# A change to a kernel

A Trainium2 kernel in raw Bass. Each change is traced through the code before it is run; then its result is given, and at the end why.

## The inputs

From the reference program:

~~~python
D_MODEL = 1024
BATCH = 1
SEQ = 1024
DEPTH = 1
N_MIXERS = 2
N_HYENA_LAYERS = (DEPTH + N_MIXERS - 1) // N_MIXERS
N_NA_LAYERS = DEPTH // N_MIXERS
GRID_W = 64
RMS_EPS = 1e-6
HY_SHORT_CONV = 3
HY_EMB_DIM = 33
HY_N_BANDS = (HY_EMB_DIM - 1) // 2
HY_FILTER_WIDTH = 64
HY_FAST_DECAY_PCT = 0.3
HY_SLOW_DECAY_PCT = 1.5
HY_DECAY_TARGET = 1e-2
NA_HEADS = 16
NA_HEAD_DIM = D_MODEL // NA_HEADS
NA_KH = 8
NA_KW = 16
FFN_HIDDEN = -(-8 * D_MODEL // (3 * 256)) * 256
CTX_LEN = 256
GLA_HEADS = 4
GLA_DK = 128
GLA_DV = 256
GLA_KW = GLA_HEADS * GLA_DK
GLA_VW = GLA_HEADS * GLA_DV
GATE_RANK = 16
GATE_NORM = 16.0
CHUNK = 64
ROPE_BASE = 10000.0
POOL_WINDOWS = (2, 4, 8, 16)
POOL_GROUPS = 4
POOL_W = D_MODEL
POOL_GW = POOL_W // POOL_GROUPS
EPS = 1e-6
IN_SPLITS = (GLA_KW, GLA_KW, GLA_VW, GLA_VW, GATE_RANK, GATE_RANK, POOL_W, POOL_W, D_MODEL, D_MODEL)
D_IN = 2 * GLA_KW + 2 * GLA_VW + 2 * GATE_RANK + 2 * POOL_W + 2 * D_MODEL
_drawn_inputs = setup_inputs
def setup_inputs(seed=0):
    out = dict(first_inputs(seed))
    for name, value in second_inputs(seed + 1).items():
        if name != "x":
            out[name + "_2"] = value
    return out
def setup_inputs(seed=0):
    import zlib
    import numpy as np
    out = dict(_drawn_inputs(seed))
    spreads = {}
    factors = {'norm_mix': 2.866,
     'norm_ffn': 10.955,
     'norm_final': 7.892,
     'hy_b_in': 3.208,
     'hy_conv_b': 3.071,
     'hy_f_b1': 8.0,
     'hy_f_b2': 8.0,
     'hy_f_b3': 8.0,
     'hy_f_freq': 8.0,
     'hy_decay': 3.054,
     'b_mod_2': 4.713,
     'hy_b_out': 8.0,
     'ctx_2': 3.375,
     'gla_norm_g_2': 5.334,
     'pool_scale_2': 5.01}
    for name, (base, spread) in spreads.items():
        noise = np.random.default_rng([zlib.crc32(name.encode()), seed]).standard_normal(out[name].shape)
        drawn = base * np.exp(spread * noise) if base else spread * noise
        out[name] = __import__('jax').numpy.asarray(drawn.astype(out[name].dtype))
    for name, factor in factors.items():
        out[name] = (out[name] * factor).astype(out[name].dtype)
    return out
~~~

## The kernel

This version passes the check below. Parts that the changes do not touch are left out, as marked.

~~~python
from contextlib import ExitStack
import numpy as np
import concourse.bass as bass
from concourse import mybir
F32 = mybir.dt.float32
F32R = mybir.dt.float32r
ACT = mybir.ActivationFunctionType
ALU = mybir.AluOpType
ds = bass.ds
P = 128
D = 1024
T = 1024
KT = D // P
# ... lines 14 to 23 left out
N1, N2 = 128, 16
HALF = N1 // 2
GROUPS = 16
# ... lines 27 to 79 left out
        self.eng, self.sem, self.n, self.base = eng, sem, 0, 0
# ... lines 81 to 83 left out
    def wait(self, but=0):
# ... lines 85 to 93 left out
def program(nc, d, out):
    ctx = ExitStack()
    with ctx:
        base = -(-nc.sbuf_base // 64) * 64
        def at(name, shape, offset, dt=F32):
            return nc.alloc_sbuf_tensor_at(name, shape, dt, offset=offset)
        def sem(name):
            return ctx.enter_context(nc.semaphore(name))
# ... lines 102 to 107 left out
        RH = o_wl + 8192
        RA = RH + 65536
        RX = RA + 65536
        RT = RX + 32768
        assert o_small + 568 <= o_raw and RT + 18880 <= nc.sbuf_usable_end
        K = 1024
# ... lines 114 to 128 left out
        X = at("X", [P, KT, T], RX)
        TT = [at(f"T{i}", [P, T], RT + 4 * K * i) for i in range(4)]
        feat = at("feat", [66, T], RA + 32 * K)
        fa = at("fa", [P, T], RA + 36 * K)
        fu = at("fu", [P, T], RA + 40 * K)
        fh = at("fh", [P, T], RA + 44 * K)
# ... lines 135 to 141 stand in the diff
        dec = at("dec", [P, T], RX + 4 * K)
        hb = at("hb", [P, N2, HALF], RX + 8 * K)
        tap = [at(f"tap{u}", [P, T], RX + 12 * K + 4 * K * u) for u in range(2)]
        gsp = [at(f"gsp{u}", [P, T], RX + 20 * K + 4 * K * u) for u in range(2)]
        gacc = at("gacc", [P, T], RX + 28 * K)
        hbs = [at(f"hbs{u}", [P, N1], RT + 16896 + 512 * u) for u in range(2)]
        S = at("S", [P, KT, T], RA)
# ... lines 149 to 154 left out
        sn = [at(f"sn{u}", [P, KT, HALF], RH + 2 * K * u) for u in range(2)]
        st_ = [at(f"st{u}", [HALF, T], RH + 4 * K + 4 * K * u) for u in range(2)]
        sa = [at(f"sa{u}", [P, T], RH + 12 * K + 4 * K * u) for u in range(2)]
        kf = [at(f"kf{u}", [P, 5, P], RX + 2560 * u) for u in range(3)]
        bs = [at(f"bs{u}", [P, T], RX + 8 * K + 4 * K * u) for u in range(2)]
        bg = [at(f"bg{u}", [P, T], RX + 16 * K + 4 * K * u) for u in range(2)]
        ga = [at(f"ga{u}", [P, 512], RX + 24 * K + 2 * K * u) for u in range(2)]
        gb = [at(f"gb{u}", [P, 512], RX + 28 * K + 2 * K * u) for u in range(2)]
# ... lines 163 to 165 left out
        YB = at("YB", [P, N2, T], RH)
# ... lines 167 to 183 left out
        SIN = at("SIN", [P, T], RX)
        V = at("V", [P, NCH, DV], RX + 4 * K)
        VC = at("VC", [P, NCC, DV], RX + 12 * K)
        SR = [at("SRF", [P, NCH, DV], RX + 16 * K), at("SRB", [P, NCH, DV], RX + 24 * K)]
        SCO = TT[0:2]
        OE, SZA, SGA = [KD[0], KD[1]], BB, ROT
# ... lines 190 to 193 left out
        W_U = T + 2 * PAD
# ... lines 195 to 202 left out
        ps = [ctx.enter_context(nc.psum_tensor(f"ps{s}", [P, 2 * 512], F32)) for s in range(4)]
        def dram(name, shape):
            return nc.dram_tensor(name, shape, F32, kind="Internal").ap()
        g1 = dram("g1", [P, N2, T])
        s1 = dram("s1", [P, N2, T])
        xs = dram("xs", [D, T])
# ... lines 209 to 216 left out
        evac = [sem(f"evac{s}") for s in range(4)]
        act_chain, dve_chain = sem("act_chain"), sem("dve_chain")
        ended = {e: sem(f"ended_{e}") for e in ("pe", "act", "dve")}
        def slot(phase, u):
            return (J0[phase] + u) % 4
        def turn(phase, u, i=0, per=0):
            return (J0[phase] + u) // 4 + i * (per // 4)
        def barrier(eng, name, p):
            eng.drain().then_inc(ended[name], 1)
            for other in ("pe", "act", "dve"):
                if other != name:
                    eng.wait_ge(ended[other], p)
# ... lines 229 to 231 left out
        class NormSems:
            def __init__(self, tag, chain=True, split=True, tiles=True):
                self.sq, self.acc, self.r, self.rb = (sem(f"{x}_{tag}") for x in ("sq", "acc", "r", "rb"))
# ... lines 235 to 242 left out
        nf1 = NormSems("fin", chain=False, split=False)
        arg_made, sin_made, hb_zero = sem("arg_made"), sem("sin_made"), sem("hb_zero")
        hbs_made, decay_made, tap_sum = sem("hbs_made"), sem("decay_made"), sem("tap_sum")
        g1_out = [sem("g1_out0"), sem("g1_out1")]
        c_made, s_made = sem("c_made"), sem("s_made")
        sn_made = sem("sn_made")
        s1_out = [sem("s1_out0"), sem("s1_out1")]
        silu_c = sem("silu_c")
        mod_in = [sem(f"mod_in{m}") for m in range(4)]
        mod_used = sem("mod_used")
        spec_in = [sem("spec_in0"), sem("spec_in1")]
# ... lines 254 to 260 stand in the diff
        x_spilled, rot_in, cx_in = sem("x_spilled"), sem("rot_in"), sem("cx_in")
        gate_abs, gate_ln, wup_in = sem("gate_abs"), sem("gate_ln"), sem("wup_in")
        dif_made, exp_made, qk_made = sem("dif_made"), sem("exp_made"), sem("qk_made")
        kdc_made, colexp = sem("kdc_made"), sem("colexp")
# ... lines 265 to 279 left out
        def vcol(name, j=0):
            return vec[:, ds(VEC[name] + j, 1)]
# ... lines 282 to 291 left out
        def evac_at(h, u):
            return h * (HJ // 4) + (turn("heads", u) + 1)
        O_ORDER = (0, 4, 2, 3, 7, 6, 1, 5)
        STATE_JOBS = ((17, 0, range(0, 4)), (18, 1, range(4, NCH)), (19, 0, range(4, NCH - 1)), (20, 1, range(1, 4)))
        def heads_pe(pe, h, free, panel_mm):
            mm = nc.tensor.matmul
# ... lines 298 to 303 left out
            for u in range(2):
                begin(u)
                for c in range(2):
                    last = mm(p(u)[:, c * 512:(c + 1) * 512], wup_h[32 * u:32 * u + 16, :],
# ... lines 308 to 310 left out
            for u in range(2):
                last = mm(p(2)[:, u * 512:u * 512 + TC], wup_h[32 * u:32 * u + 16, :],
# ... lines 313 to 407 left out
        def heads_act(act, h, ch):
# ... lines 409 to 412 left out
            def copied(u, out_, in_, **kw):
                A_(out_, in_, ACT.Copy, **kw).then_inc(evac[slot("heads", u)], 1)
            for u, t in ((0, TT[0]), (1, TT[2])):
                act.wait_ge(aux_done, aux_at(h, u + 1))
                steady(act)
                A_(t[:, :], p(u)[:, :], ACT.Abs, bias=vcol(("b_gf", "b_gb")[u], h)).then_inc(gate_abs, 1)
# ... lines 419 to 494 left out
        def heads_dve(dve, h, ch):
# ... lines 496 to 506 left out
            V_.tensor_scalar(TT[1][:, :], p(0)[:, :], vcol("b_gf", h), 0.0, ALU.add, ALU.min).then_inc(ev(0), 1)
# ... lines 508 to 513 left out
            V_.tensor_scalar(TT[3][:, :], p(1)[:, :], vcol("b_gb", h), 0.0, ALU.add, ALU.min).then_inc(ev(1), 1)
# ... lines 515 to 648 left out
        def _(sp):
            for t, n in ((feat, "feat"), (fw1, "fw1")):
                sp.dma_start(t[:, :], d[n]).then_inc(feat_in, 16)
            def panel(n, s):
                sp.dma_start(wraw[:, s, :, :], d["panels"][ds(n, 1), :, :].rearrange("a p (k m) -> (a p) k m", k=8)
# ... lines 654 to 657 left out
            for k in range(4):
                sp.dma_start(X[:, 2 * k:2 * k + 2, :], xv[:, 2 * k:2 * k + 2, :]).then_inc(x_in[k], 16)
# ... lines 660 to 663 left out
            def panels(lo, hi):
                assert lo >= 2 and (hi - lo) % 2 == 0
                with sp.Fori(0, (hi - lo) // 2) as i:
                    for u in range(2):
                        n = lo + u + i * 2
                        sp.wait_ge(split_made, n - 1)
# ... lines 670 to 675 stand in the diff
                sp.dma_start(t[:, :], d[n]).then_inc(filt_in, 16)
# ... lines 677 to 683 stand in the diff
                    panel(i * 2 + (u + 6), u)
                    for j in range(2):
                        m = 2 * u + j
# ... lines 687 to 720 stand in the diff
            sp.dma_start(CX[:, :, :], d["ctxT"].rearrange("(k p) t -> p k t", p=P)).then_inc(cx_in, 16)
            panels(N0["up2"] + 2, N0["lrx"])
            sp.wait_ge(aux_done, A0["mix"] + 32)
            sp.dma_start(wup_h[:, :], d["wup"][:, 0:DK]).then_inc(wup_in, 16)
# ... lines 725 to 732 left out
            def head_stores(h):
                sp.wait_ge(aux_done, aux_at(h, 3))
                sp.dma_start(wup_h[:, :], d["wup"][:, ds(h * DK + DK, DK)]).then_inc(wup_in, 16)
                for e in range(2):
                    sp.wait_ge(on_made, h * 2 + (e + 1))
                    sp.dma_start(ond[ds(h * 2 + e, 1), :, :].rearrange("k p t -> (k p) t"), OE[e][:, :]
                                 ).then_inc(on_out[e], 16)
            for u in range(HP):
                sp.wait_ge(split_made, n + u - 1)
                panel(n + u, (n + u) % 2)
                if u == 2:
                    sp.wait_ge(nf1.h, KT)
                    sp.dma_start(xsv, X[:, :, :]).then_inc(x_spilled, 16)
# ... lines 746 to 754 left out
            panels(n, n + HP)
# ... lines 756 to 763 left out
            panels(n + 1, NPANELS)
# ... lines 765 to 792 left out
        def _(pe):
            mm = nc.tensor.matmul
# ... lines 795 to 808 left out
start=(q == 0 and w is whi and a == 0), stop=(q == nk - 1 and w is wlo))
# ... lines 810 to 827 left out
            def norm_spread(phase, n, r, width=T):
# ... lines 829 to 832 left out
                last.then_inc(n.rb, 1)
# ... lines 834 to 857 left out
            with pe.Fori(0, 2) as i:
                for q in range(4):
# ... lines 860 to 865 left out
                    for u in range(2):
                        p = begin(1 + u)
                        pe.wait_ge(hbs_made, g * 2 + (u + 1))
                        for c in range(2):
                            last = mm(p[:, c * 512:(c + 1) * 512], hbs[u][:, :], wtap[:, c * 512:(c + 1) * 512],
                                      start=True, stop=True)
                        last.then_inc(aux_done, 1)
                    for u in range(2):
                        p = begin(3 + u)
                        pe.wait_ge(evac[slot("mix", o + 1 + u)], turn("mix", o + 1 + u, i, 20) + 1)
                        for c in range(2):
                            last = mm(p[:, c * 512:(c + 1) * 512], cc("dft_g"), tap[u][:, c * 512:(c + 1) * 512],
                                      start=True, stop=True)
                        last.then_inc(aux_done, 1)
            with pe.Fori(0, N2 // 2) as i:
                for u in range(2):
                    free("sfwd", u, i, 4)
                    pe.wait_ge(sn_made, i * 2 + u + 1)
                    steady(pe)
                    for e in range(KT):
                        last = nc.tensor.transpose(ps[slot("sfwd", u)][0:HALF, e * P:(e + 1) * P], sn[u][:, e, :], ident)
                    last.then_inc(aux_done, 1)
                for u in range(2):
                    free("sfwd", 2 + u, i, 4)
                    pe.wait_ge(evac[slot("sfwd", u)], turn("sfwd", u, i, 4) + 1)
                    for c in range(2):
                        last = mm(ps[slot("sfwd", 2 + u)][:, c * 512:(c + 1) * 512], cc("dft_s", HALF),
                                  st_[u][:, c * 512:(c + 1) * 512], start=True, stop=True)
                    last.then_inc(aux_done, 1)
            free("tapnorm", 0)
            pe.wait_ge(tap_sum, N2)
            for e in range(KT):
# ... lines 898 to 904 stand in the diff
            def inverse(n):
                g, c = n // 2, n % 2
                if n >= 2:
                    pe.wait_ge(spec_ev, n - 1)
                for q, (m, src) in enumerate(((4, ya), (1, yb))):
# ... lines 910 to 932 stand in the diff
                free("inv", e)
                for m in range(N2):
                    last = mm(ps[slot("inv", e)][:, m * HALF:(m + 1) * HALF], YB[:, m, e * P:(e + 1) * P], cc("idft"),
                              start=True, stop=True)
# ... lines 937 to 956 left out
            norm_sums("normf", (TT[2], nf1, KT + 1), (TT[3], n3, KT + 1))
# ... lines 958 to 964 left out
            norm_spread("normf", nf1, nr[:, 0:8])
            free("lrx", 0)
            panel_mm(ps[slot("lrx", 0)], ws, H, T, 8, (n3.lo, 0)).then_inc(panel_done, 1)
            for q in ("lr", "lrx"):
                pe.wait_ge(evac[slot(q, 0)], turn(q, 0) + 1)
# ... lines 970 to 994 left out
        def _(act):
            A_ = nc.scalar.activation
            ch = Steps(act, act_chain)
            def square(n, src, k, ring=TT):
                act.wait_ge(n.acc, k + 1)
                A_(ring[k % 2][:, :], src, ACT.Square).then_inc(n.sq, 1)
# ... lines 1001 to 1004 left out
            def norm_hi(n, hi, shift=None, ring=TT):
                for k in range(KT):
                    act.wait_ge(n.h, k + 1)
                    if shift is None:
                        A_(hi(k), ring[k % 2][:, :], ACT.Copy).then_inc(n.hi, 1)
# ... lines 1010 to 1013 left out
            def gained_hi(n, src, dst, gain):
                A_(dst, src, ACT.Copy, scale=gain).then_inc(n.hi, 1)
            act.wait_ge(vec_in, 16)
            for k in range(KT):
                act.wait_ge(x_in[k // 2], 16)
                gained_hi(n1, X[:, k, :], H[:, 0, k, :], vcol("norm_mix", k))
                square(n1, X[:, k, :], k)
# ... lines 1021 to 1026 left out
            def middle(slot_, count, n, t, f):
                act.wait_ge(evac[slot_], count)
                steady(act)
                A_(t[:, :], zp[:, 1:T + 1], ACT.Identity, scale=vcol("cw1", f), bias=vcol("cb", f)).then_inc(c_made, 1)
            def first_z(phase, n, f):
                middle(slot(phase, 0), turn(phase, 0) + 1, n, (ca, cb_)[n % 2], f)
            sine(0)
            act.wait_ge(n1.rb, 1)
            A_(R1[:, :], ps[slot("norm1", 0)][:, :], ACT.Copy).then_inc(evac[slot("norm1", 0)], 1)
            act.wait_ge(filt_in, 80)
            ch.link(A_(dec[:, :], dec[:, :], ACT.Abs))
            for u in range(2):
                act.sem_inc(g1_out[u], 16)
# ... lines 1040 to 1045 left out
            A_(crep[:, :], crep[:, :], ACT.Silu).then_inc(silu_c, 1)
            first_z("zin2", 2, 9)
            first_z("zin3", 3, 17)
            with act.Fori(0, 3) as i:
                for u in range(4):
                    middle(slot("zin4", u), turn("zin4", u, i, 4) + 1, i * 4 + u, (ca, cb_)[u % 2],
                           i * 2 + (10 + 8 * (u % 2) + u // 2))
            def decays(n2, u):
                for r in (0, HALF):
                    i_ = A_(hbs[u][r:r + HALF, r:r + HALF], hb[r:r + HALF, ds(n2, 1), :].rearrange("p a b -> p (a b)"),
                            ACT.Copy)
                i_.then_inc(hbs_made, 1)
                A_(tap[u][:, :], dec[:, :], ACT.Exp, scale=cst[:, ds(n2 + CST["tneg"], 1)],
# ... lines 1059 to 1071 stand in the diff
                        act.wait_ge(g1_out[u], g * 16 + 16)
                        A_(gsp[u][:, :], ps[s][:, :], ACT.Copy).then_inc(evac[s], 1)
                        act.wait_ge(evac[s], turn("mix", o + 3 + u, i, 20) + 1)
                        act.dma_start(g1[:, ds(g * 2 + u, 1), :], gsp[u][:, :].unsqueeze(1)).then_inc(g1_out[u], 16)
                        if q not in tail:
                            act.wait_ge(tap_sum, g * 2 + (u + 1))
                            steady(act)
# ... lines 1079 to 1103 stand in the diff
                if n >= 2:
                    act.wait_ge(yb_in[c], 16 * (n // 2))
                A_(yi[c][:, :], ps[2 * c + 1][:, 512:1024], ACT.Copy).then_inc(spec_ev, 1)
                act.wait_ge(spec_ev, n + 1)
                act.dma_start(YB[8 * (n // 2):8 * (n // 2) + 8, :, 512 * c:512 * c + 512], yi[c][:, :]
                              ).then_inc(yb_in[c], 16)
            for n in range(2 * GROUPS):
# ... lines 1111 to 1113 left out
                act.wait_ge(spec_gm, 2 * n + 1)
                A_(ga[c][:, :], ps[2 * c][:, 512:1024], ACT.Copy).then_inc(spec_g, 1)
                act.wait_ge(spec_gm, 2 * n + 2)
                A_(gb[c][:, :], ps[2 * c + 1][:, 0:512], ACT.Copy).then_inc(spec_g, 1)
# ... lines 1118 to 1124 stand in the diff
            for e in range(KT):
                if e >= 2:
                    act.wait_ge(evac[slot("inv", e - 2)], turn("inv", e - 2) + 1)
                A_(TT[e % 2][:, :], S[:, e, :], ACT.Copy, scale=vcol("skip", e)).then_inc(skip_made, 1)
# ... lines 1129 to 1131 left out
            def residual_squares(ph, n, src, gain=None):
                with act.Fori(0, 2) as i:
                    for u in range(4):
                        e = i * 4 + u
                        x = src[:, ds(e, 1), :].rearrange("p a t -> p (a t)")
                        act.wait_ge(evac[slot(ph, u)], turn(ph, u, i, 4) + 1)
                        steady(act)
                        if gain is not None:
                            gained_hi(n, x, H[:, 0, ds(e, 1), :].rearrange("p a t -> p (a t)"), vcol(gain, e))
# ... lines 1141 to 1143 left out
            residual_squares("wout", n2, X, "norm_ffn")
            rsqrt(n2)
            act.wait_ge(n2.rb, 1)
            A_(TT[3][:, :], ps[slot("norm2", 0)][:, :], ACT.Copy).then_inc(evac[slot("norm2", 0)], 1)
            def ff_act(f, t, g, gturn):
# ... lines 1149 to 1153 left out
                A_(A[:, 0, ds(t, 1), :].rearrange("p a t -> p (a t)"), TT[2][:, :], ACT.Copy).then_inc(ff_hi, 1)
            ff_act(0, 0, slot("first", 0), turn("first", 0))
            ff_act(1, 1, slot("second", 1), turn("second", 1))
            f0 = 0
            for p, nf in enumerate(FPARTS):
# ... lines 1159 to 1163 left out
                for q, (ph, trips) in enumerate(UPS[p]):
                    t0 = 2 * q if p else 2
                    with act.Fori(0, trips) as i:
                        for u in range(2):
                            g = slot(ph, 2 * u)
                            ff_act(i * 2 + (f0 + t0 + u), i * 2 + (t0 + u), g, turn(ph, 2 * u, i, 4))
# ... lines 1170 to 1175 left out
            with act.Fori(0, 2) as i:
                for u in range(4):
                    e = i * 4 + u
                    act.wait_ge(evac[slot("down2", u)], turn("down2", u, i, 4) + 1)
                    act.wait_ge(nf1.acc, e + 1)
                    steady(act)
                    x = X[:, ds(e, 1), :].rearrange("p a t -> p (a t)")
                    A_(TT[0][:, :], x, ACT.Square).then_inc(nf1.sq, 1)
                    act.wait_ge(n3.acc, e + 1)
# ... lines 1185 to 1190 stand in the diff
            act.wait_ge(panel_done, N0["lrx"] + 1)
            A_(LRT[0:48, 0:T], ps[slot("lrx", 0)][0:48, :], ACT.Copy).then_inc(evac[slot("lrx", 0)], 1)
            for u in range(2):
                act.sem_inc(on_out[u], 16)
# ... lines 1195 to 1199 left out
            for q, t in enumerate(O_ORDER):
                if q == 2:
                    act.wait_ge(on_made, 2 * HEADS)
                if t >= KT - 2:
                    src = OE[t % 2]
                else:
                    src = TT[q % 4 if q < 4 else q - 6]
# ... lines 1207 to 1209 left out
                A_(A[:, 0, t, :], src[:, :], ACT.Copy).then_inc(za_hi, 1)
# ... lines 1211 to 1214 left out
                if q == 3:
                    for u in range(2):
                        act.wait_ge(ga_out[u], 16 * (HEADS + 1))
                    for k in range(4):
                        act.dma_start(X[:, 2 * k:2 * k + 2, :], gad[2 * k:2 * k + 2, :, :].rearrange("k p t -> p k t")
                                      ).then_inc(ga_in, 16)
            with act.Fori(0, 2) as i:
                for u in range(4):
                    e = i * 4 + u
                    act.wait_ge(ma_made, e + 1)
                    act.dma_start(mad[ds(e, 1), :, :].rearrange("k p t -> (k p) t"),
                                  X[:, ds(e, 1), :].rearrange("p a t -> p (a t)")).then_inc(ma_out, 16)
            act.wait_ge(pool_pad, 1)
            for g in range(4):
# ... lines 1229 to 1232 left out
                for u in range(2):
                    s = slot("pool", 6 * g + u)
                    act.wait_ge(panel_done, N0["pool"] + 4 * g + u + 1)
                    A_(up[u][:, PAD:PAD + T], ps[s][:, :], ACT.Copy).then_inc(evac[s], 1)
# ... lines 1237 to 1240 left out
                for m in range(2):
                    act.wait_ge(evac[slot("pool", 6 * g + 4 + m)], turn("pool", 6 * g + 4 + m) + 1)
                    A_(A[:, 0, 2 * g + m, :], TT[2 + m][:, :], ACT.Copy).then_inc(pb_hi, 1)
# ... lines 1244 to 1250 left out
            def ma_load(e, u):
                act.dma_start(TT[2 + u][:, :], mad[ds(e, 1), :, :].rearrange("k p t -> (k p) t")).then_inc(ma_in[u], 16)
            def merged_hi(e, u):
                act.wait_ge(mb_made, e + 1)
                steady(act)
                A_(H[:, 0, ds(e, 1), :].rearrange("p a t -> p (a t)"), TT[u][:, :], ACT.Copy).then_inc(m_hi, 1)
# ... lines 1257 to 1275 left out
        def _(dve):
# ... lines 1277 to 1291 left out
            def norm_rstd(n, phase, v, r, q):
                w = v.shape[1]
                dve.wait_ge(aux_done, A0[phase] + 1)
                V_.tensor_scalar(v, ps[slot(phase, 0)][:, 0:w], 1.0 / D, EPS, ALU.mult, ALU.add).then_inc(n.var, 1)
                newton(n, v, r, q)
            def norm_tiles(n, phase, src, gain, hi=None, lo=None, shift=None, ring=TT, width=T):
                r = ps[slot(phase, 0)][:, 0:width]
                def low(k):
                    dve.wait_ge(n.hi, k + 1)
                    t = ring[k % 2][:, :]
                    if shift is None:
                        i_ = V_.tensor_tensor(lo(k), t, hi(k).bitcast(F32), ALU.subtract)
                    else:
                        i_ = V_.scalar_tensor_tensor(out=lo(k), in0=t, scalar=shift(k), in1=hi(k).bitcast(F32),
                                                     op0=ALU.add, op1=ALU.subtract)
                    i_.then_inc(n.lo, 1)
                dve.wait_ge(n.rb, 1)
                for k in range(KT):
                    if k >= 2 and hi is not None:
                        dve.wait_ge(n.lo, k - 1)
                    V_.scalar_tensor_tensor(out=src(k) if hi is None else ring[k % 2][:, :], in0=src(k),
                                            scalar=gain(k), in1=r, op0=ALU.mult, op1=ALU.mult).then_inc(n.h, 1)
                    if k and hi is not None:
                        low(k - 1)
                dve.wait_ge(n.h, KT)
                dve.sem_inc(evac[slot(phase, 0)], 1)
                if hi is not None:
                    low(KT - 1)
# ... lines 1320 to 1323 left out
            def x_tile(k):
                return X[:, k, :]
            def argument(l):
# ... lines 1327 to 1333 left out
                dve.wait_ge(evac[s], turn(phase, u) + 1)
# ... lines 1335 to 1363 left out
            dve.wait_ge(evac[slot("norm1", 0)], turn("norm1", 0) + 1)
# ... lines 1365 to 1375 left out
            def s_conv(n, e, h):
                t = (ca, cb_)[h]
                conv(n, e + (8 + 8 * h), t[:, :], t[:, :])
                if h:
                    V_.tensor_tensor(S[:, ds(e, 1), :].rearrange("p a t -> p (a t)"), ca[:, :], cb_[:, :],
                                     ALU.mult).then_inc(s_made, 1)
                    dve.wait_ge(s_made, e + 1)
# ... lines 1383 to 1389 left out
            with dve.Fori(0, 3) as i:
                ch.enter(i, 8 + 8 + 1)
                for u in range(4):
                    z_tile(slot("zin4", u), turn("zin4", u, i, 4) + 1, i * 4 + (N0["zin4"] + u),
                           i * 2 + (10 + 8 * (u % 2) + u // 2))
                    for j in range(2):
                        m = 2 * u + j
                        dve.wait_ge(mod_in[m % 4], i * 32 + 16 * (m // 4 + 1))
                        for w in range(2):
                            i_ = V_.tensor_tensor_reduce(mprod[:, :], mw[m % 4][:, :], crep[:, w * D:(w + 1) * D], 1.0, 0.0,
                                                         ALU.mult, ALU.add, macc[:, m, w:w + 1])
                            if w:
                                i_.then_inc(mod_used, 1)
                                dve.wait_ge(mod_used, i * 8 + (m + 1))
# ... lines 1404 to 1407 left out
                ch.link(V_.tensor_tensor(mod[:, ds(i * 8, 8), :], macc[:, :, :],
                                         vec[:, ds(i * 8 + VEC["b_mod"], 8)].unsqueeze(2).to_broadcast([P, 8, 2]), ALU.add))
# ... lines 1410 to 1414 left out
            with dve.Fori(0, 2) as i:
                ch.enter(i, 16)
                for q in range(4):
                    o, g = 5 * q, i * 4 + q
                    z_tile(slot("mix", o), turn("mix", o, i, 20) + 1, g + N0["mix"], g)
# ... lines 1420 to 1424 left out
                    for u in range(2):
                        s = slot("mix", o + 1 + u)
                        dve.wait_ge(evac[s], turn("mix", o + 1 + u, i, 20) + 1)
                        ch.link(V_.scalar_tensor_tensor(out=tabs[:, :], in0=tap[u][:, :], scalar=-1.0, in1=tap[u][:, :],
                                                        op0=ALU.mult, op1=ALU.max))
                        V_.tensor_tensor(gacc[:, :], tabs[:, :], gacc[:, :], ALU.add).then_inc(tap_sum, 1)
                        dve.wait_ge(tap_sum, g * 2 + (u + 1))
                    conv(g + N0["mix"], g, ca[:, :], G0[:, ds(g, 1), :].rearrange("p a t -> p (a t)"))
                ch.leave(2, 16)
            with dve.Fori(0, N2 // 2) as i:
                for u in range(2):
                    s = slot("sfwd", 2 + u)
                    dve.wait_ge(aux_done, i * 4 + (A0["sfwd"] + 3 + u))
                    dve.wait_ge(s1_out[u], i * 16 + 16)
                    V_.tensor_copy(sa[u][:, :], ps[s][:, :]).then_inc(evac[s], 1)
            for u in range(2):
                dve.wait_ge(s1_out[u], 16 * (N2 // 2 + 1))
# ... lines 1442 to 1448 stand in the diff
                if n >= 2:
                    dve.wait_ge(spec_inv, n - 1)
# ... lines 1451 to 1457 stand in the diff
                                 ).then_inc(y_lo, 1)
            for e in range(KT):
                s, y = slot("inv", e), TT[2 + e % 2]
                dve.wait_ge(skip_made, e + 1)
# ... lines 1462 to 1464 left out
                V_.scalar_tensor_tensor(out=y[:, :].rearrange("p (a b) -> p a b", b=N2),
                                        in0=ps[s][:, :].rearrange("p (b a) -> p a b", a=HALF),
                                        scalar=rn[:, e:e + 1], in1=TT[e % 2][:, :].rearrange("p (a b) -> p a b", b=N2),
                                        op0=ALU.mult, op1=ALU.add).then_inc(evac[s], 1)
                dve.wait_ge(evac[s], turn("inv", e) + 1)
# ... lines 1470 to 1476 left out
            with dve.Fori(0, 2) as i:
                for u in range(4):
                    e = i * 4 + u
                    dve.wait_ge(panel_done, e + (N0["wout"] + 1))
                    x = X[:, ds(e, 1), :].rearrange("p a t -> p (a t)")
                    V_.scalar_tensor_tensor(out=x, in0=ps[slot("wout", u)][:, :], scalar=vcol("b_out", e), in1=x,
                                            op0=ALU.add, op1=ALU.add).then_inc(evac[slot("wout", u)], 1)
                    dve.wait_ge(evac[slot("wout", u)], turn("wout", u, i, 4) + 1)
                    gained_lo(n2, e, x, H[:, 1, ds(e, 1), :].rearrange("p a t -> p (a t)"),
                              H[:, 0, ds(e, 1), :].rearrange("p a t -> p (a t)"), vcol("norm_ffn", e))
                    add_square(n2, e, TT[2][:, :], TT[u % 2][:, :])
            norm_rstd(n2, "norm2", nv[:, 0:8], nr[:, 0:8], nq[:, 0:8])
            dve.wait_ge(evac[slot("norm2", 0)], turn("norm2", 0) + 1)
            def ff_dve(f, t, pg, pu, gs, gturn, us, uturn):
# ... lines 1491 to 1498 left out
                V_.tensor_tensor(A[:, 1, ds(t, 1), :].rearrange("p a t -> p (a t)"), TT[2][:, :],
                                 A[:, 0, ds(t, 1), :].rearrange("p a t -> p (a t)").bitcast(F32),
                                 ALU.subtract).then_inc(ff_lo, 1)
                dve.wait_ge(ff_lo, f + 1)
            def jobs2(a, u, b, v):
                return (N0[a] + u + 1, N0[b] + v + 1, slot(a, u), turn(a, u), slot(b, v), turn(b, v))
            ff_dve(0, 0, *jobs2("first", 0, "second", 0))
            ff_dve(1, 1, *jobs2("second", 1, "second", 2))
            ch.link(V_.tensor_tensor(gfm[:, :], mgs[:, :, 0], vec[:, VEC["norm_final"]:VEC["norm_final"] + 8], ALU.mult))
            f0 = 0
            for p, nf in enumerate(FPARTS):
# ... lines 1510 to 1514 left out
                for q, (ph, trips) in enumerate(UPS[p]):
                    t0 = 2 * q if p else 2
                    with dve.Fori(0, trips) as i:
                        for u in range(2):
                            g, v = 2 * u, 2 * u + 1
                            ff_dve(i * 2 + (f0 + t0 + u), i * 2 + (t0 + u), i * 4 + (N0[ph] + g + 1),
                                   i * 4 + (N0[ph] + v + 1), slot(ph, g), turn(ph, g, i, 4), slot(ph, v),
                                   turn(ph, v, i, 4))
                    if last:
# ... lines 1524 to 1526 left out
                        else:
                            norm_tiles(ncx, "normcb", lambda k: CX[:, k, :], lambda k: mgs[:, k, 1:2],
# ... lines 1529 to 1532 left out
                if last:
                    dve.wait_ge(ncx.h, KT)
                    sum_start(nf1, TT[2][:, :], 1)
                    sum_start(n3, TT[3][:, :], 1)
                with dve.Fori(0, 2) as i:
                    for u in range(4):
                        e = i * 4 + u
                        dve.wait_ge(panel_done, e + (N0[ph] + 1))
                        x = X[:, ds(e, 1), :].rearrange("p a t -> p (a t)")
                        V_.tensor_tensor(x, ps[slot(ph, u)][:, :], x, ALU.add).then_inc(evac[slot(ph, u)], 1)
                        dve.wait_ge(evac[slot(ph, u)], turn(ph, u, i, 4) + 1)
                        if last:
                            add_square(nf1, e, TT[2][:, :], TT[0][:, :], 1)
                            add_square(n3, e, TT[3][:, :], TT[1][:, :], 1)
            sl = slot("normf", 0)
            dve.wait_ge(aux_done, A0["normf"] + 1)
            ch.link(V_.tensor_scalar(nv[:, 0:8], ps[sl][:, 0:8], 1.0 / D, EPS, ALU.mult, ALU.add))
            ch.link(V_.tensor_scalar(nv[:, 8:16], ps[sl][:, 8:16], 1.0 / D, None, ALU.mult))
            V_.scalar_tensor_tensor(out=nv[:, 8:16], in0=nv[:, 0:8], scalar=EPS, in1=nv[:, 8:16],
                                    op0=ALU.mult, op1=ALU.add).then_inc(n3.var, 1)
            newton(n3, nv[:, :], nr[:, :], nq[:, :])
# ... lines 1554 to 1560 stand in the diff
                heads_dve(dve, h, ch)
                ch.leave(HEADS, HEAD_STEPS)
            for u in range(2):
                dve.wait_ge(ga_out[u], 16 * (HEADS + 1))
            for q, t in enumerate(O_ORDER):
                src = OE[t % 2] if t >= KT - 2 else TT[q % 4 if q < 4 else q - 6]
                dve.wait_ge(za_hi, q + 1)
                V_.tensor_tensor(A[:, 1, t, :], src[:, :], A[:, 0, t, :].bitcast(F32), ALU.subtract).then_inc(za_lo, 1)
            dve.wait_ge(ga_in, 64)
            with dve.Fori(0, 2) as i:
                for u in range(4):
                    e, s = i * 4 + u, slot("mixa", u)
                    x = X[:, ds(e, 1), :].rearrange("p a t -> p (a t)")
                    dve.wait_ge(panel_done, e + (N0["mixa"] + 1))
                    V_.tensor_tensor(x, x, ps[s][:, :], ALU.mult).then_inc(evac[s], 1)
                    dve.wait_ge(evac[s], turn("mixa", u, i, 4) + 1)
# ... lines 1577 to 1583 left out
            for g, w in enumerate(POOL_WINDOWS):
                dve.wait_ge(pool_in, 32 * (g + 1))
                for u in range(2):
                    s = slot("pool", 6 * g + u)
                    dve.wait_ge(evac[s], turn("pool", 6 * g + u) + 1)
                    src, span, width, q = up[u], 1, W_U, 0
                    while span < w:
                        width -= span
                        dst = (wa, wb)[q % 2]
                        ch.link(V_.tensor_tensor(dst[:, 0:width], src[:, 0:width], src[:, span:span + width], ALU.add))
                        src, span, q = dst, span * 2, q + 1
                    lo = PAD - w // 2
                    ch.link(V_.tensor_tensor(pd[u][:, :], src[:, lo:lo + T], icnt[:, :], ALU.mult))
                    V_.tensor_tensor(pd[u][:, :], pd[u][:, :], up[u][:, PAD:PAD + T], ALU.subtract).then_inc(pd_made, 1)
                    dve.wait_ge(pd_made, 2 * g + u + 1)
                for m in range(2):
                    s = slot("pool", 6 * g + 4 + m)
                    dve.wait_ge(aux_done, A0["pool"] + 2 * g + m + 1)
                    dve.wait_ge(evac[slot("pool", 6 * g + 2 + m)], turn("pool", 6 * g + 2 + m) + 1)
                    V_.scalar_tensor_tensor(out=TT[2 + m][:, :], in0=ps[s][:, :], scalar=vcol("pool_scale", 2 * g + m),
# ... lines 1604 to 1608 left out
            with dve.Fori(0, KT // 4) as i:
                for u in range(4):
# ... lines 1611 to 1614 left out
                    dve.wait_ge(evac[s], turn("mixb", u, i, 4) + 1)
# ... lines 1616 to 1635 left out
def _constants():
# ... lines 1637 to 1670 left out
    kf = np.zeros((GROUPS, P, 5, P))
# ... lines 1672 to 1788 left out
~~~

## The check

Each version is built for the chip and then run in the instruction-level simulator with its race detector on. The run must end, and the outputs must be finite and agree with the reference within bounds. A version can fail by a data race, a semaphore race, a deadlock, NaN or inf, wrong values, a read of memory that it has not written, or a refusal by the build. The simulator fills memory that was never written with NaN and refuses most reads of bytes that still belong to an earlier tile.

## Change 1, to the kernel above

~~~diff
--- before.py
+++ after.py
@@ -135,7 +135,7 @@
         fw1 = at("fw1", [66, P], RA + 8 * K)
         fw2 = at("fw2", [P, P], RA + 8 * K + 512)
         fw3 = at("fw3", [P, P], RA + 9 * K)
-        crep = at("crep", [P, 2 * D], RX + 12 * K)
+        crep = at("crep", [P, 2 * D], RX + 20 * K)
         mw = [at(f"mw{m}", [P, D], RA + 48 * K + 4 * K * m) for m in range(4)]
         mprod = at("mprod", [P, D], RX + 28 * K)
         wtap = at("wtap", [P, T], RX)
@@ -254,7 +254,7 @@
         spec_gm, spec_xm, spec_g, spec_y, spec_inv, spec_ev = (
             sem(f"spec_{x}") for x in ("gm", "xm", "g", "y", "inv", "ev"))
         yb_in = [sem("yb_in0"), sem("yb_in1")]
-        kf_in = [sem(f"kf_in{u}") for u in range(3)]
+        kg_in = [sem(f"kg_in{u}") for u in range(3)]
         skip_made, y_made, y_hi, y_lo = sem("skip_made"), sem("y_made"), sem("y_hi"), sem("y_lo")
         xr_in = sem("xr_in")
         sg_made, ff_prod, ff_hi, ff_lo = (sem(x) for x in ("sg_made", "ff_prod", "ff_hi", "ff_lo"))
@@ -670,6 +670,7 @@
                         panel(n, (lo + u) % 2)
             def modp(f, m):
                 sp.dma_start(mw[m][:, :], d["modp"][ds(f, 1), :, :].rearrange("a p k -> (a p) k")).then_inc(mod_in[m], 16)
+            panels(2, 4)
             sp.wait_ge(n1.lo, KT)
             sp.wait_ge(n1.acc, KT + 2)
             for t, n in ((wtap, "wtap"), (dec, "dec")):
@@ -677,7 +678,7 @@
             sp.dma_start(crep[:, :], d["cvec"].to_broadcast([P, 2 * D])).then_inc(filt_in, 16)
             for m in range(4):
                 modp(m, m)
-            panels(2, 6)
+            panels(4, 6)
             with sp.Fori(0, 5) as i:
                 for u in range(2):
                     sp.wait_ge(split_made, i * 2 + (u + 5))
@@ -687,34 +688,33 @@
                         sp.wait_ge(mod_used, i * 4 + (m + 1))
                         modp(i * 4 + (m + 4), m)
             panels(16, 24)
+            g1r = g1.rearrange("p n t -> (p n) t")
+            s1r = s1.rearrange("p n t -> (p n) t")
+            def filter_load(g):
+                if g >= 3:
+                    sp.wait_ge(spec_inv, 2 * g - 4)
+                sp.dma_start(bg[g % 2][:, :], g1r[g * P:(g + 1) * P, :]).then_inc(kg_in[g % 3], 16)
+                sp.dma_start(kf[g % 3][:, :, :].rearrange("p a m -> p (a m)"), d["kfft"][g, :, :]).then_inc(kg_in[g % 3], 16)
+            for u in range(2):
+                sp.wait_ge(g1_out[u], 16 * (N2 // 2 + 1))
+            filter_load(0)
+            filter_load(1)
             with sp.Fori(0, N2 // 2) as i:
                 for u in range(2):
                     s = slot("sfwd", 2 + u)
                     sp.wait_ge(evac[s], turn("sfwd", 2 + u, i, 4) + 1)
                     sp.dma_start(s1[:, ds(i * 2 + u, 1), :], sa[u][:, :].unsqueeze(1)).then_inc(s1_out[u], 16)
             for u in range(2):
-                sp.wait_ge(g1_out[u], 16 * (N2 // 2 + 1))
                 sp.wait_ge(s1_out[u], 16 * (N2 // 2 + 1))
-            sp.wait_ge(ended["pe"], 1)
-            sp.wait_ge(ended["act"], 1)
-            g1r = g1.rearrange("p n t -> (p n) t")
-            s1r = s1.rearrange("p n t -> (p n) t")
-            def spec_load(g):
-                u = g % 2
-                for t, src in ((bg[u][:, :], g1r[g * P:(g + 1) * P, :]), (bs[u][:, :], s1r[g * P:(g + 1) * P, :])):
-                    sp.dma_start(t, src).then_inc(spec_in[u], 16)
-            def kfft_load(g):
-                sp.dma_start(kf[g % 3][:, :, :].rearrange("p a m -> p (a m)"), d["kfft"][g, :, :]).then_inc(kf_in[g % 3], 16)
             for g in range(GROUPS):
                 if g >= 2:
                     sp.wait_ge(spec_xm, 2 * g - 2)
-                spec_load(g)
-                if g >= 3:
-                    sp.wait_ge(spec_inv, 2 * g - 4)
-                kfft_load(g)
-            sp.wait_ge(ended["pe"], 2)
-            sp.wait_ge(ended["act"], 2)
-            sp.wait_ge(ended["dve"], 2)
+                sp.dma_start(bs[g % 2][:, :], s1r[g * P:(g + 1) * P, :]).then_inc(spec_in[g % 2], 16)
+                if g >= 2:
+                    filter_load(g)
+            sp.wait_ge(ended["pe"], 1)
+            sp.wait_ge(ended["act"], 1)
+            sp.wait_ge(ended["dve"], 1)
             sp.dma_start(X[:, :, :], xv).then_inc(xr_in, 16)
             panels(24, N0["up2"] + 2)
             sp.wait_ge(panel_done, N0["up2"])
@@ -898,7 +898,9 @@
                 last = mm(ps[slot("tapnorm", 0)][:, e:e + 1], gacc[:, e * P:(e + 1) * P], ones[:, 0:1],
                           start=True, stop=True)
             last.then_inc(aux_done, 1)
-            barrier(pe, "pe", 1)
+            for u in range(N2 * 2 - 3, N2 * 2):
+                pe.wait_ge(evac[slot("sfwd", u)], turn("sfwd", u) + 1)
+            pe.wait_ge(evac[slot("tapnorm", 0)], turn("tapnorm", 0) + 1)
             def bank(c, b):
                 s = 2 * c + b // 2
                 return ps[s][:, (b % 2) * 512:(b % 2) * 512 + 512]
@@ -910,23 +912,29 @@
                     pe.wait_ge(spec_y, 2 * n + q + 1)
                     last = mm(bank(c, 3), kf[g % 3][:, m, :], src[c][:, :], start=(q == 0), stop=(q == 1))
                 last.then_inc(spec_inv, 1)
-            for n in range(2 * GROUPS):
+            def filter_spectra(n):
                 g, c = n // 2, n % 2
-                u = g % 2
                 if c == 0:
-                    pe.wait_ge(spec_in[u], 32 * (g // 2 + 1))
-                    pe.wait_ge(kf_in[g % 3], 16 * (g // 3 + 1))
+                    pe.wait_ge(kg_in[g % 3], 32 * (g // 3 + 1))
                 if n >= 2:
                     pe.wait_ge(spec_g, 2 * n - 2)
                 for m, b in ((2, 1), (3, 2)):
-                    mm(bank(c, b), kf[g % 3][:, m, :], bg[u][:, c * 512:(c + 1) * 512], start=True, stop=True
+                    mm(bank(c, b), kf[g % 3][:, m, :], bg[g % 2][:, c * 512:(c + 1) * 512], start=True, stop=True
                        ).then_inc(spec_gm, 1)
-                mm(bank(c, 0), kf[g % 3][:, 0, :], bs[u][:, c * 512:(c + 1) * 512], start=True, stop=True
+            filter_spectra(0)
+            filter_spectra(1)
+            for n in range(2 * GROUPS):
+                g, c = n // 2, n % 2
+                if n >= 2:
+                    filter_spectra(n)
+                if c == 0:
+                    pe.wait_ge(spec_in[g % 2], 16 * (g // 2 + 1))
+                mm(bank(c, 0), kf[g % 3][:, 0, :], bs[g % 2][:, c * 512:(c + 1) * 512], start=True, stop=True
                    ).then_inc(spec_xm, 1)
                 if n:
                     inverse(n - 1)
             inverse(2 * GROUPS - 1)
-            barrier(pe, "pe", 2)
+            barrier(pe, "pe", 1)
             for u in range(2):
                 pe.wait_ge(yb_in[u], 16 * GROUPS)
             for e in range(KT):
@@ -1059,13 +1067,21 @@
                    bias=cst[:, ds(n2 + CST["tmask"], 1)]).then_inc(decay_made, 1)
             act.wait_ge(const_in, 16)
             act.wait_ge(hb_zero, 1)
-            act.wait_ge(mod_used, 24)
             for u in range(2):
                 decays(u, u)
+            act.wait_ge(mod_used, 24)
+            Sv = S[:, :, :].rearrange("p k (a b) -> p k a b", b=N2)
+            def gather(n, u):
+                A_(sn[u][:, :, :], Sv[:, :, :, ds(n, 1)].rearrange("p k a b -> p k (a b)"), ACT.Copy
+                   ).then_inc(sn_made, 1)
             def mixed(i, steps, tail):
                 for q in steps:
                     o, g = 5 * q, i * 4 + q
                     middle(slot("mix", o), turn("mix", o, i, 20) + 1, g, ca, g)
+                    if q in tail:
+                        act.wait_ge(s_made, KT)
+                        gather(0, 0)
+                        gather(1, 1)
                     for u in range(2):
                         s = slot("mix", o + 3 + u)
                         act.wait_ge(aux_done, i * 16 + (A0["mix"] + 4 * q + 3 + u))
@@ -1079,25 +1095,15 @@
                             decays(g * 2 + (u + 2), u)
             mixed(0, range(4), ())
             mixed(1, range(4), (3,))
-            for u in range(2):
-                act.wait_ge(g1_out[u], 16 * (N2 // 2 + 1))
-            act.wait_ge(s_made, KT)
-            Sv = S[:, :, :].rearrange("p k (a b) -> p k a b", b=N2)
-            def gather(n, u):
-                A_(sn[u][:, :, :], Sv[:, :, :, ds(n, 1)].rearrange("p k a b -> p k (a b)"), ACT.Copy
-                   ).then_inc(sn_made, 1)
             def transposed(i):
                 for u in range(2):
                     act.wait_ge(aux_done, i * 4 + (A0["sfwd"] + 1 + u))
                     A_(st_[u][:, :], ps[slot("sfwd", u)][0:HALF, :], ACT.Copy).then_inc(evac[slot("sfwd", u)], 1)
-            gather(0, 0)
-            gather(1, 1)
             with act.Fori(0, N2 // 2 - 1) as i:
                 transposed(i)
                 for u in range(2):
                     gather(i * 2 + u + 2, u)
             transposed(N2 // 2 - 1)
-            barrier(act, "act", 1)
             def spec_inverse(n):
                 c = n % 2
                 act.wait_ge(spec_inv, n + 1)
@@ -1118,7 +1124,7 @@
                 if n:
                     spec_inverse(n - 1)
             spec_inverse(2 * GROUPS - 1)
-            barrier(act, "act", 2)
+            barrier(act, "act", 1)
             def y_hi_of(e):
                 act.wait_ge(y_made, e + 1)
                 A_(A[:, 0, e, :], TT[2 + e % 2][:, :], ACT.Copy).then_inc(y_hi, 1)
@@ -1185,6 +1191,8 @@
                     steady(act)
                     A_(TT[1][:, :], x, ACT.Square, scale=vcol("norm_final", e)).then_inc(n3.sq, 1)
             rsqrt(n3, 16)
+            act.wait_ge(nf1.rb, 1)
+            A_(TT[3][:, :], ps[slot("normf", 0)][:, :], ACT.Copy).then_inc(evac[slot("normf", 0)], 1)
             norm_hi(n3, h_hi, lambda k: mod[:, k, 0:1])
             act.wait_ge(aux_done, A0["lr"] + 1)
             A_(LRT[0:48, T:T + TC], ps[slot("lr", 0)][0:48, 0:TC], ACT.Copy).then_inc(evac[slot("lr", 0)], 1)
@@ -1442,7 +1450,6 @@
             s = slot("tapnorm", 0)
             dve.wait_ge(aux_done, A0["tapnorm"] + 1)
             V_.reciprocal(rn[:, :], ps[s][:, 0:8]).then_inc(evac[s], 1)
-            barrier(dve, "dve", 1)
             for n in range(2 * GROUPS):
                 c = n % 2
                 dve.wait_ge(spec_xm, n + 1)
@@ -1451,7 +1458,7 @@
                 for q, (t, gg) in enumerate(((ya, ga), (yb, gb))):
                     dve.wait_ge(spec_g, 2 * n + q + 1)
                     V_.tensor_tensor(t[c][:, :], ps[2 * c][:, 0:512], gg[c][:, :], ALU.mult).then_inc(spec_y, 1)
-            barrier(dve, "dve", 2)
+            barrier(dve, "dve", 1)
             def y_lo_of(e):
                 dve.wait_ge(y_hi, e + 1)
                 V_.tensor_tensor(A[:, 1, e, :], TT[2 + e % 2][:, :], A[:, 0, e, :].bitcast(F32), ALU.subtract
@@ -1554,7 +1561,11 @@
             dve.wait_ge(n3.r, 1)
             dve.sem_inc(nf1.r, 1)
             norm_tiles(n3, "norm3", x_tile, lambda k: gfm[:, k:k + 1], h_hi, h_lo, lambda k: mod[:, k, 0:1])
-            norm_tiles(nf1, "normf", x_tile, lambda k: vcol("norm_final", k))
+            dve.wait_ge(evac[slot("normf", 0)], turn("normf", 0) + 1)
+            for k in range(KT):
+                V_.scalar_tensor_tensor(out=X[:, k, :], in0=X[:, k, :], scalar=vcol("norm_final", k), in1=TT[3][:, :],
+                                        op0=ALU.mult, op1=ALU.mult).then_inc(nf1.h, 1)
+            dve.wait_ge(nf1.h, KT)
             dve.wait_ge(rot_in, 32)
             with dve.Fori(0, HEADS) as h:
                 ch.enter(h, HEAD_STEPS)
~~~

### Trace

1. The hunks, in order.
- H1: `crep` (8 KiB) moves from RX+12K..20K to RX+20K..28K.
- H2: `kf_in` becomes `kg_in`.
- H3, H4: `panels(2, 4)` moves ahead of the `n1` waits; the later call becomes `panels(4, 6)`.
- H5 (SP): `filter_load` loads `bg` and `kf` on `kg_in`. Groups 0 and 1 are issued after the `g1_out` waits and before the `s1` stores. The `ended` waits before the spectral loads go, and the later ones drop to 1.
- H6 (PE): barrier 1 is replaced by `evac` waits on sfwd jobs 29..31 and tapnorm.
- H7 (PE): `filter_spectra` is split out; `spec_in` counts 16 per load.
- H8 (ACT): `decays(0..1)` moves ahead of `mod_used >= 24`; the first two gathers move into the tail of `mixed`.
- H9 (ACT): the `g1_out` waits, the `s_made` wait and barrier 1 go.
- H10: the ACT barrier is renumbered.
- H11 (ACT): a copy of the normf slot into `TT[3]`, incrementing `evac`.
- H12, H13 (DVE): barrier 1 goes, the other is renumbered.
- H14 (DVE): `norm_tiles(nf1, ...)` is replaced by an inline loop reading `TT[3]`.

2. H1 and H8. `decays` writes `tap` at RX+12K..20K, which no longer holds `crep`. `crep` now covers `gsp[0..1]`. The `gsp` writes are in `mixed`, after `act.wait_ge(mod_used, 24)`, and the last `crep` read raises `mod_used` to 3 x 8 = 24. `mprod` starts at RX+28K, exactly where `crep` ends. The `crep` load still follows the `n1.lo` and `n1.acc` waits, so `X` is free there.

3. H3, H4. Panels 2 and 3 wait `split_made >= 1` and `>= 2` and write only `wraw`. The code raising `split_made` is left out.

4. Early `bg` loads. `bg[0..1]` are RX+16K..24K, over `tap[1]` and `gsp[0]`. SP waits `g1_out[u] >= 144`: 16 preset plus 8 stores of 16. The last stores have then finished reading `gsp` and writing `g1`. Those stores follow the PE `dft_g` matmuls that read `tap`. Does the wait also cover the DVE read of `tap[1]` at g = 7? The line is `scalar_tensor_tensor(out=tabs, in0=tap[u], ...)`, followed by `tap_sum` reaching 16. ACT waits on `tap_sum` only `if q not in tail`, so at i = 1, q = 3 it skips that wait. PE's mix job 3+u waits `evac[slot("mix", o + 1 + u)]`, which is the same count DVE waits for before its read; it does not wait for the read. In the passing code SP waited `s1_out` and `ended["pe"] >= 1`, and PE had passed `pe.wait_ge(tap_sum, N2)` by then. H5 issues `filter_load(0)` before both. In the printed lines nothing orders the DMA write of `bg[0]` after the DVE read of `tap[1]`. The lines that form `tap` from PSUM (1420 to 1424) and the `begin` helper are left out.

5. Early `kf` loads. `kf[0]` is RX..RX+2560 and `kf[1]` is RX+2560..5120, over `wtap` and the first 1 KiB of `dec`. The last `wtap` read is a PE matmul that precedes the `dft_g` jobs, and matmuls complete in program order by the Trainium skill, "TensorE: Matmul & The Clock Gate". The last `dec` read is `decays(15, 1)` at g = 6, whose `tap` feeds job 3+u of g = 7 and so the last store. Both lie behind `g1_out >= 144`.

6. Early gathers. `sn` is RH..RH+4K. The `at` line of `G0` is left out, so an overlap with the DVE `conv(..., G0[:, g])` at g = 7 cannot be settled. `s_made >= 8` still guards the read of `S`.

7. Spectral counts. `kg_in[g % 3] >= 32 * (g // 3 + 1)`: g = 0 gives 32, g = 3 gives 64, g = 15 gives 192, two DMAs each. Load g = 3 waits `spec_inv >= 2`, which follows PE's wait for 32, so no later increment fills an earlier wait. `bg[g % 2]` for g >= 2 follows `spec_xm >= 2g - 2`, the matmul of n = 2g-3, issued after both `bg` reads of group g-2. `spec_in[g % 2]`: g = 2 waits 32, g = 15 waits 128, eight loads. No cycle appears: load g needs `inverse(2g - 5)`, run at n = 2g-4.

8. Removed barriers, SBUF. `ga[1]` (RX+26K) and `ga[0]` overlay `gsp[1]`; the ACT writes follow `spec_gm`, hence `kg_in`, hence `g1_out >= 144`. `gb` overlays `gacc`, read by the tapnorm matmuls before `spec_gm`. `bs` overlays `hb` and `tap[0]` and follows `s1_out >= 144`, raised behind DVE's sfwd copies. `YB` at RH overlays `sa`; its first DMA follows `spec_inv`, `spec_xm` and `spec_in`, so also `s1_out`. `rn` is written by the reciprocal whose `evac` PE now awaits.

9. H6. sfwd has 8 trips x 4 = 32 jobs. Jobs 29, 30, 31 and tapnorm occupy four consecutive slots if tapnorm follows sfwd, and `free("tapnorm", 0)` covers job 28. All four PSUM tensors are then evacuated before `bank()` is written. `J0` and `free` are left out.

10. H11 against `TT[3]`. `norm_sums("normf", (TT[2], nf1, ...), (TT[3], n3, ...))` reads `TT[3]` before `nf1.rb`, so the copy comes after it. The ring uses `TT[0..1]` only. `evac` for normf still gets one increment, now from ACT. Who raises `nf1.rb`? `norm_spread("normf", nf1, nr[:, 0:8])`, which by the printed order comes after the `dve.sem_inc(nf1.r, 1)` that precedes DVE's `norm_tiles(n3)`. ACT now waits for it before `norm_hi(n3)`. DVE's tile loop waits `n3.rb`, then `low(0)` waits `n3.hi`, which needs ACT past `nf1.rb`. The normf spread precedes the lrx panel, the first printed PE wait on `n3.lo`, so no cycle forms in the printed lines; lines 958 to 964 are left out.

11. H14. The operands are two SBUF tensors starting at partition 0, fp32, which VectorE accepts. The read of `TT[3]` waits on the normf `evac` count that the ACT copy raises. The in-place writes of `X` follow `dve.wait_ge(n.h, KT)` in `norm_tiles(n3)`. The next writer of `TT[3]` is in `heads_dve`, after `dve.wait_ge(nf1.h, KT)`. The removed `dve.wait_ge(nf1.rb, 1)` is implied by the ACT chain. The normf slot is now released earlier, after the last read of it.

12. Is step 4 closed indirectly? `g1_out[1] >= 144` implies ACT's last `gsp[1]` copy, PE's last `dft_g` job and the `evac` of slot o+2. The `free` inside `begin(4)` concerns an earlier turn of its own slot. If DVE makes `tap[1]` and raises that `evac`, its abs read comes afterwards, preceded by the `tap[0]` abs and add, and only `tap_sum` marks it. No chain from `tap_sum >= 16` reaches `filter_load(0)`.

13. Weighing. The semaphore counts agree, the barriers are renumbered consistently, and no new operand is illegal. The one open pair is the DMA write of `bg[0]` at RX+16K against the last DVE read of `tap[1]`, unordered on every schedule as far as the printed lines go, and met at the end of the mix phase. The `sn` overlap is unsettled and would be of the same kind. The forecast is a data race reported by the detector.

Verdict before the run: it fails with a data race (chance of passing: 14 in 100).

### Result

The version failed with a data race.

~~~text
RaceCondition: Single-core race (core 0)
WRITE(bg0_111) without proper synchronization with prior op READ(tap1_87) which is DVE instruction #301, but this WRITE is only synchronized with DVE instructions through #298. The current op is SDMA packets on HWDGE queue of SP (qSPDynamicHW) engines 0,1,2,3,4,5,6,7,8,9,10,11,12,13,14,15 (#61 on engine 0).
Prior Instruction I-9240 : DVE TensorScalarPtr wait:S[evac1]>=R[DVE_tmp_9230] out=[dt.float32@tabs_99_set:[[1024, 128], [1, 1024]]] in=[dt.float32@tap1_87_set:[[1024, 128], [1, 1024]], -1, dt.float32@tap1_87_set:[[1024, 128], [1, 1024]]] op0=AluOpType.mult reverse0=False op1=AluOpType.max reverse1=False apply_transpose=False is_tensor_scalar_addr=False is_scalar_tensor_tensor=True is_tensor_tensor_scan=False negate_second_output=False  update:S[dve_chain]++1
Current Instruction I-307 :  SP DMACopy wait:S[g1_out1]>=144 out=[dt.float32@bg0_111_set:[[1024, 128], [1, 1024]]] in=[dt.float32@g1_set:[[1024, 128], [1, 1024]]] queue=qSPDynamicHW mode=Copy oob_is_err=True cce_op=AluOpType.bypass single_packet=False ant_dge_precooked=True  update:S[kg_in0]+=16
~~~

## Trying a fix

Steps 4 and 12 found it: `bg0` at RX+16K is `tap1`. DVE #301, I-9240, is the `tabs` read; SP's I-307 waits `g1_out1` >= 144 and is ordered only through DVE #298. H5's early `filter_load(0)` set it off. SP must wait for all 16 `tap_sum` increments before loading.

~~~diff
--- before.py
+++ after.py
@@ -698,4 +698,5 @@
             for u in range(2):
                 sp.wait_ge(g1_out[u], 16 * (N2 // 2 + 1))
+            sp.wait_ge(tap_sum, N2)
             filter_load(0)
             filter_load(1)
~~~

The sixteenth `tap_sum` increment comes from the add into `gacc`, which needs `tabs` and so follows the last read of `tap1`. The count ends at 16, as PE's own wait expects, and no mix job needs a filter load, so no cycle forms. The wait also covers `bs[1]` over `tap[0]`. What remains is a second fault behind the first: left-out placements of `ya`, `yb`, `yi` and `G0`, or the normf copy. These look ordered by the spectral and norm chains. Chance of passing: 82 in 100.

The patched version passed the check.

The run confirms that the `tap_sum` wait cures the race; the patched version was not run on a chip. The wait adds one DVE add beyond the read. It holds more than the race needs: `kf[0]` and `filter_load(1)` queue behind it on SP, though `bg[1]` overlays `gsp[0]`, not `tap`. The `s1` stores lose nothing, because each waits for a DVE sfwd copy, and DVE issues those after its own wait for the sixteenth `tap_sum`. The forecast's view of `ya`, `yb`, `yi` and `G0` guessed at left-out lines. No run tested the other hunks alone.

## Why change 1 failed

A write must be ordered after every earlier read of the same bytes, and a wait that reaches one reader does not by itself reach another; the message names the one that was missed. Before the change, several waits protected the load, among them `s1_out[u] >= 144`, behind DVE's sfwd copies, which follow its waits on `tap_sum`, and `ended["pe"] >= 1`, behind PE's `pe.wait_ge(tap_sum, N2)`.

The hazard is real on a chip too: the Trainium skill, "Trainium Architecture — The Big Picture", states that engines synchronize only through semaphores.

The trace in hindsight. Steps 4 and 12 decided it. Step 12 is false in "only `tap_sum` marks it": the read itself updates `dve_chain` through `ch.link`, and `tap_sum` is raised by the add after it. SP waits on neither before the load, so the conclusion stands.

Steps 3, 4, 6, 9, 10 and 12 rested on left-out lines. The message settles step 12's doubt: no unseen line orders the load after the read. Step 6's possible `sn` and `G0` overlap was not reported in the patched version, which keeps the early gathers; that settles it for the checker only.

To carry over. When a load is moved ahead of a barrier into bytes that an earlier buffer still aliases, list every engine that reads the old buffer and check that the remaining waits reach each last read. A chain through one reader does not by itself cover another reader that starts from the same semaphore count.
